# A change to a kernel

A Trainium2 kernel in raw Bass. Each change is traced through the code before it is run; then its result is given, and at the end why.

## The inputs

From the reference program:

~~~python
D_MODEL = 1024
BATCH = 1
SEQ = 256
DEPTH = 2
CTX_LEN = 256
GRID_W = 64
EPS = 1e-6
MLSTM_HEADS = 4
MLSTM_HEAD_DIM = D_MODEL // 8
MLSTM_WIDTH = MLSTM_HEADS * MLSTM_HEAD_DIM
MLSTM_CHUNK = 128
FORGET_BIAS = 4.0
SGU_GROUPS = 4
SGU_WIDTH = D_MODEL // 4
SGU_CHUNK = 128
CONV_WIDTH = D_MODEL // 4
CONV_K = 31
MIX_WIDTH = MLSTM_WIDTH + SGU_WIDTH + CONV_WIDTH
FFN_HIDDEN = int(math.ceil(8 * D_MODEL / 3 / 256)) * 256
Q_OFF = 0
K_OFF = MLSTM_WIDTH
V_OFF = 2 * MLSTM_WIDTH
O_OFF = 3 * MLSTM_WIDTH
GATE_OFF = 4 * MLSTM_WIDTH
SGU_OFF = GATE_OFF + 4 * MLSTM_HEADS
CONV_OFF = SGU_OFF + 2 * SGU_WIDTH
IN_COLS = CONV_OFF + 2 * CONV_WIDTH
HEAD_DIM = 64
N_HEADS = D_MODEL // HEAD_DIM
HEADS_A = N_HEADS // 2
HEADS_B = N_HEADS - HEADS_A
GQA_GROUP = 4
KV_A = HEADS_A // GQA_GROUP
KV_B = HEADS_B // GQA_GROUP
WINDOW = 128
Q_BLOCK = 128
HEADS_C = D_MODEL // (2 * HEAD_DIM)
FFN_HIDDEN_2 = ((8 * D_MODEL // 3 + 255) // 256) * 256
ROPE_THETA = 10000.0
NEG_INF = -1e30
def setup_inputs(seed=0):
    out = dict(first_inputs(seed))
    for name, value in second_inputs(seed + 1).items():
        if name != "x":
            out[name + "_2"] = value
    return out
def setup_inputs(seed=0):
    import zlib
    import numpy as np
    out = dict(_drawn_inputs(seed))
    spreads = {}
    factors = {'norm1_g': 5.265,
     'mlstm_g': 8.0,
     'sgu_ln_g': 8.0,
     'sgu_ln_b': 8.0,
     'sgu_b': 8.0,
     'conv_b': 8.0,
     'conv_ln_g': 8.0,
     'conv_ln_b': 8.0,
     'norm2_g': 6.511,
     'final_g': 2.76,
     'norm_mix_w_2': 8.0,
     'norm_ffn_w_2': 6.717,
     'ev_qn_a_2': 8.0,
     'ev_kn_a_2': 8.0,
     'ev_qn_b_2': 8.0,
     'ev_kn_b_2': 8.0,
     'ev_sink_a_2': 8.0,
     'od_qn_2': 8.0,
     'od_kn_2': 8.0,
     'od_lq1_2': 64.0,
     'od_lk1_2': 64.0,
     'od_lq2_2': 4.819,
     'od_lk2_2': 53.261,
     'od_subln_2': 64.0}
    for name, (base, spread) in spreads.items():
        noise = np.random.default_rng([zlib.crc32(name.encode()), seed]).standard_normal(out[name].shape)
        drawn = base * np.exp(spread * noise) if base else spread * noise
        out[name] = __import__('jax').numpy.asarray(drawn.astype(out[name].dtype))
    for name, factor in factors.items():
        out[name] = (out[name] * factor).astype(out[name].dtype)
    return out
~~~

## The kernel

This version passes the check below. Parts that the changes do not touch are left out, as marked.

~~~python
import math
import numpy as np
import concourse.bass as bass
from concourse import mybir
from concourse.alu_op_type import AluOpType as ALU
F32 = mybir.dt.float32
F32R = mybir.dt.float32r
ACT = mybir.ActivationFunctionType
AX = mybir.AxisListType
P = 128
D = 1024
KD = D // P
SEQ = 256
TOK = 2 * SEQ
TC = TOK // P
X, C = slice(0, SEQ), slice(SEQ, TOK)
EPS = 1e-6
GRID_W = 64
# ... lines 19 to 28 left out
SLOTS = 4
HUGE = 3.0e38
B_MOD, N1, N2 = 0, 48, 56
B_QKVO, B_SC, M_G, SL_G, SL_B, C_B, CL_G, CL_B, B_GATE = 64, 80, 88, 92, 94, 96, 98, 100, 102
QN_A, KN_A, QN_B, KN_B, SUB = 64, 65, 66, 67, 68
FINAL_G = 32
G_TAB, CW_TAB, L_TAB = 0, 1, (2, 3, 4, 5)
Q_T, K_T, V_T, O_T, U_T, SV_T, CA_T, CG_T = 0, 4, 8, 12, 16, 18, 20, 22
N_OUT = (TOK, SEQ, TOK, SEQ)
# ... lines 38 to 46 stand in the diff
        for part, count in parts:
            self.begin[part] = n
            self.begin[part, "end"] = n = n + count
    def at(self, part, i):
        return self.sem, self.begin[part] + i + 1
    def end(self, part):
        return self.sem, self.begin[part, "end"]
class Item:
    def __init__(self, w, row0, k, col0, c):
        self.src = w[row0:row0 + k * P, col0:col0 + c].rearrange("(k p) c -> p k c", p=P)
        self.k, self.c, self.tiles = k, c, c // P
class Plan:
# ... lines 59 to 64 stand in the diff
        A = self.A
        self.item, self.proj, self.outp, self.gu, self.down = [], {}, {}, {}, {}
        def add(*a):
            self.item.append(Item(*a))
            return len(self.item) - 1
        for L in range(4):
# ... lines 71 to 86 left out
        for it in self.item:
# ... lines 88 to 93 stand in the diff
            return nc.alloc_sbuf_tensor(name, list(shape), F32)
        self.ident, self.mean_d, self.mean_c = sb("ident", P, P), sb("mean_over_d", P, P), sb("mean_over_256", P, P)
        self.halves, self.swap = sb("mean_over_head_halves", P, P), sb("rope_swap", P, P)
        self.cos, self.sin = sb("cos", P, SEQ), sb("sin", P, SEQ)
        self.blocked, self.window = sb("blocked", P, 2, P), sb("window", P, 2, P)
        self.eps = sb("eps", P, 1)
        self.zrow, self.orow = sb("zeros_row", 64, P), sb("ones_row", 64, P)
        self.xT = sb("xT", P, KD, TOK)
        self.ring = sb("weight_slots", P, SLOTS, SLOT)
        self.w_high = nc.alloc_sbuf_tensor("weights_high", [P, 2, SLOT], F32R)
        self.w_low = nc.alloc_sbuf_tensor("weights_low", [P, 2, SLOT], F32R)
# ... lines 105 to 111 stand in the diff
        self.sgu_bb = sb("sgu_bias_rows", P, 2, 2, P)
# ... lines 113 to 120 stand in the diff
        self.SCR = SCR = 2048 + 2 * KD * TOK
        sb("arena", P, 24 * TOK + SCR + KD * TOK + 16)
        y_at = region + (24 * TOK + SCR) * 4
        scr_at = region + 24 * TOK * 4
        at = nc.alloc_sbuf_tensor_at
        self.yT = at("yT", [P, KD, TOK], F32, offset=y_at)
# ... lines 127 to 131 left out
        self.scr = at("scratch", [P, SCR], F32, offset=scr_at)
# ... lines 133 to 139 stand in the diff
        self.prod = self.scr[:, 2 * TOK:4 * TOK].rearrange("p (b n) -> p b n", b=2)
        self.gate_w = self.big[:, Q_T:Q_T + 2, :].rearrange("p a (b c) -> p (a b) c", c=P)
        yT, big = self.yT, self.big
# ... lines 143 to 160 left out
    def cut(self, at, *shapes):
        out = []
        for dims in shapes:
# ... lines 164 to 169 left out
            out.append(a)
            at += n
# ... lines 172 to 177 stand in the diff
    def signals(self):
        nc = self.nc
# ... lines 180 to 198 stand in the diff
        assert {p for p, _ in sums} == set(order)
        self.first_squared = S("first_squares_made", (0, 8))
        self.squared = S("squares_made", *((p, 8) for p in order if p != "first"))
        self.square_added = S("squares_added", *((p, 8) for p in order))
# ... lines 203 to 250 left out
        self.att_prod, self.att_out = S("attention_products", *((L, units[L]) for L in att)), S("attention_out", *((L, units[L]) for L in att))
# ... lines 252 to 269 stand in the diff
        pool.wait_ge(*m.gates_done.end(L))
        pool.memset(m.v_x[:, :, :, HD:W1], 1.0).then_inc(m.ones_set.sem, 1)
def tensor_program(m, pe):
    bank, ident, xT, yT, big = m.bank, m.ident, m.xT, m.yT, m.big
    h_high, h_low = m.h_high, m.h_low
    def mm(o, w, r, start, stop, shared=False):
        return pe.matmul(o, w, r, start=start, stop=stop, skip_group_check=shared)
    def mm3(o, w, x, start, stop):
        mm(o, w[0], x[0], start, False)
        mm(o, w[0], x[1], False, False)
        return mm(o, w[1], x[0], False, stop)
    def turn(o, a):
# ... lines 282 to 295 stand in the diff
        else:
# ... lines 297 to 305 stand in the diff
        c = slice(t * P, (t + 1) * P)
        if e >= 4:
            pe.wait_ge(*m.projected.at(L, e - 4))
# ... lines 309 to 322 stand in the diff
            projected_tile(L, e, n, lambda k: m.norm_low.at(("mix", L), 2 * k + 1))
# ... lines 324 to 337 left out
        for part in range(2):
# ... lines 339 to 393 left out
    def mlstm(L):
# ... lines 395 to 445 left out
        for e in range(10):
            if e < 8:
                weights_of(e, *units[e])
            if 1 <= e <= 8:
# ... lines 450 to 455 stand in the diff
                i = turn(bank[j][:, c * P:(c + 1) * P], m.H[:, c, j * HD:(j + 1) * HD])
            i.then_inc(m.post_turned.sem, 1)
    def mixer_out(L):
        n = N_OUT[L]
        per = n // SEQ
        for e in range(KD):
# ... lines 462 to 472 left out
# ... lines 473 to 487 stand in the diff
                    if p == 6:
                        pe.wait_ge(*m.added.at(("down", L, 0), per * (6 + 2 * t) - 1))
                    elif f >= 2:
                        pe.wait_ge(*(m.prod_made if side else m.silu_made).at(L, f - 2))
                    for k in range(KD):
                        if t == 0 and k in (0, KD // 2):
                            weights(g, k // (KD // 2))
                        if f == 0 and side == 0:
# ... lines 496 to 503 stand in the diff
        for f in range(KD):
# ... lines 505 to 516 left out
# ... lines 517 to 527 stand in the diff
# ... lines 528 to 531 left out
    def norm_rope(L, tiles, sq):
        def summed(e):
# ... lines 534 to 538 left out
        def rotated(e):
# ... lines 540 to 542 left out
            mm(bank[2 + e % 2][:, X], m.swap[:, :], big[:, tiles[e][0], X], True, True).then_inc(m.swapped.sem, 1)
        for e in range(len(tiles) + 2):
            if e < len(tiles):
# ... lines 546 to 551 stand in the diff
        def scores(e):
# ... lines 553 to 555 left out
            for a, (q, kk) in enumerate(u["maps"]):
# ... lines 557 to 561 left out
                if u["mask"] is not None:
                    at, which = u["mask"]
# ... lines 564 to 614 left out
    def odd_mixer(L):
# ... lines 616 to 626 left out
# ... lines 627 to 638 stand in the diff
        mlstm(L)
        mixer_out(L)
        if L == 1:
# ... lines 642 to 656 stand in the diff
# ... lines 657 to 675 left out
def vector_program(m, dve):
    bank, xT, yT, big, cols, rs = m.bank, m.xT, m.yT, m.big, m.cols, m.rs
    tt, ts, stt, column = dve.tensor_tensor, dve.tensor_scalar, dve.scalar_tensor_tensor, m.column
    def muladd(o, a, s, b, op0=ALU.mult, op1=ALU.add):
        return stt(out=o, in0=a, scalar=s, in1=b, op0=op0, op1=op1)
    def low_weights(g):
        it = m.item[g]
        w = it.k * it.c
        for q in range(2):
            c = slice(q * w // 2, (q + 1) * w // 2)
            dve.wait_ge(*m.high_made.at(0, 2 * g + q))
            tt(m.w_low[:, g % 2, c], m.ring[:, g % SLOTS, c], m.w_high[:, g % 2, c].bitcast(F32), ALU.subtract).then_inc(m.low_made.sem, 1)
# ... lines 688 to 727 stand in the diff
        if also:
            dve.wait_ge(*m.root.at(also, 1))
        dve.wait_ge(*m.gains.at(L, 2 * which + 1))
# ... lines 731 to 772 left out
        part = t[32 * d:32 * d + 32]
# ... lines 774 to 830 left out
    def conv_taps(L):
# ... lines 832 to 834 left out
        rows = SEQ // GRID_W
# ... lines 836 to 844 left out
        out, n, before = [], 2, [1] * len(chains_)
# ... lines 846 to 860 left out
    def conv_steps(L, taps, turn):
        for o, i_, t, before, at in taps:
            if at == turn:
                dve.wait_ge(*m.conv.at(L, before))
                muladd(o, i_, t, o).then_inc(m.conv.sem, 1)
# ... lines 866 to 878 stand in the diff
                elif e == 2:
                    gate_weights(L)
            else:
# ... lines 882 to 896 left out
                elif s in (13, 15):
# ... lines 898 to 905 stand in the diff
            layer_norm(L, 1, part, n)
    def mlstm(L):
# ... lines 908 to 970 left out
        for e in range(10):
            if e < 8:
                weights_of(e, *units[e])
            if 1 <= e <= 8:
# ... lines 975 to 980 stand in the diff
        tt(m.post_sq[:, 0:N, :], Hv, Hv, ALU.mult).then_inc(m.post_v.sem, 1)
        dve.wait_ge(*m.post_v.at(L, 0))
        dve.tensor_reduce(m.post_ms[:, 0:N], m.post_sq[:, 0:N, :], AX.X, ALU.add).then_inc(m.post_v.sem, 1)
# ... lines 984 to 988 left out
    def cut_y(L):
        n = N_OUT[L]
        for k in range(KD):
            dve.wait_ge(*m.y_high.at(L, k))
            tt(m.h_low[:, k, 0:n], yT[:, k, 0:n], m.h_high[:, k, 0:n].bitcast(F32), ALU.subtract).then_inc(m.y_low.sem, 1)
    def add_gated(part, f, b, L, gate, n):
        for v in range(n // SEQ):
            t = slice(v * SEQ, (v + 1) * SEQ)
# ... lines 997 to 1010 stand in the diff
            next_weights(gate)
# ... lines 1012 to 1020 stand in the diff
                dve.wait_ge(*m.tile_done.at(0, m.item[up].first_tile + t))
# ... lines 1022 to 1043 stand in the diff
        dve.tensor_copy(o, bank[b][:, :].rearrange("p (c q) -> p c q", c=TC)).then_inc(m.v_tokens.sem, 1)
    def norm_rope(L, tiles, gain_of, r_, t1):
# ... lines 1046 to 1050 left out
        def rotated(e):
# ... lines 1052 to 1056 left out
            tt(xx, xx, t1[:, e % 2, :], ALU.add).then_inc(m.rotated.sem, 1)
        for e in range(len(tiles) + 2):
            if 1 <= e <= len(tiles):
# ... lines 1060 to 1065 stand in the diff
        def scores(e):
# ... lines 1067 to 1158 left out
    def odd_mixer(L):
# ... lines 1160 to 1167 left out
        for k in range(KD):
# ... lines 1169 to 1171 left out
                dve.wait_ge(*m.sub_v.end(L))
# ... lines 1173 to 1210 stand in the diff
    def ln_exp_tables():
        act.preload_act_table_set("natural_log_exp_and_others")
    def high_weights(g):
        it = m.item[g]
        w = it.k * it.c
        act.wait_ge(m.slot_filled[g % SLOTS], 16 * (g // SLOTS + 1))
        if g >= 2:
            act.wait_ge(*m.tile_done.at(0, m.item[g - 2].last_tile))
        for q in range(2):
            c = slice(q * w // 2, (q + 1) * w // 2)
            F(m.w_high[:, g % 2, c], m.ring[:, g % SLOTS, c], ACT.Copy).then_inc(m.high_made.sem, 1)
# ... lines 1222 to 1235 stand in the diff
        F(yT[:, 2 + k % 4, t], xT[:, k, t], ACT.Square).then_inc(m.squared.sem, 1)
    def rstd(place, t, b=7):
        ln_exp_tables()
        act.wait_ge(*m.square_added.end(place))
        F(rs[:, t], bank[b][:, t], ACT.Ln, bias=m.eps[:, :]).then_inc(m.root.sem, 1)
        act.wait_ge(*m.root.at(place, 0))
# ... lines 1242 to 1257 stand in the diff
        act.wait_ge(*m.gates_done.end(L))
        F(g_, bank[7][0:64, :], ACT.Identity, bias=bias[0:64, :]).then_inc(m.gate_act.sem, 1)
        F(m.lf, bank[7][64:P, :], ACT.Identity, bias=bias[64:P, :]).then_inc(m.gate_act.sem, 1)
# ... lines 1261 to 1263 left out
        F(a, a, ACT.Exp, scale=-1.0).then_inc(m.gate_act.sem, 1)
        act.wait_ge(*m.gate_act.at(L, 3))
        F(a, a, ACT.Ln, bias=m.orow[:, 0:1]).then_inc(m.gate_act.sem, 1)
# ... lines 1267 to 1280 left out
    def layer_norm(L, which, part, n):
# ... lines 1282 to 1294 left out
        else:
            bias = column(L_TAB[L], (SL_B, CL_B)[which], 2)
# ... lines 1297 to 1307 left out
    def mlstm_projection(L):
        n, tab = N_OUT[L], L_TAB[L]
        normed(0, L, TOK)
# ... lines 1311 to 1322 stand in the diff
                projected_tile(L, e, f, big[:, tile, 0:n], n, bias=column(tab, B_SC + e))
# ... lines 1324 to 1330 left out
            else:
# ... lines 1332 to 1340 left out
                elif 9 <= s <= 11:
# ... lines 1342 to 1349 stand in the diff
        n = N_OUT[L]
# ... lines 1351 to 1354 left out
        for e in range(10):
# ... lines 1356 to 1359 left out
            if 1 <= e <= 8:
# ... lines 1361 to 1363 left out
                    act.wait_ge(*m.normal.at(L, (3 * ((e - 3) // 2), 3 * ((e - 3) // 2) + 1)[(e - 3) % 2]))
# ... lines 1365 to 1370 stand in the diff
        ms = m.post_ms[:, 0:nch * HEADS]
        act.wait_ge(*m.post_v.at(L, 1))
        F(ms, ms, ACT.Ln, bias=m.eps[:, :], scale=1.0 / HD).then_inc(m.post_s.sem, 1)
        act.wait_ge(*m.post_s.at(L, 4))
        F(ms, ms, ACT.Exp, scale=-0.5).then_inc(m.post_s.sem, 1)
# ... lines 1376 to 1380 left out
    def mixer_out(L):
        n = N_OUT[L]
        for e in range(KD):
            if e % 2 == 0:
# ... lines 1385 to 1392 stand in the diff
            next_weights(gate)
            for t in range(2):
                f = 2 * p + t
                local = f if p < 6 else f - 12
                if t == 1:
                    next_weights(up)
                act.wait_ge(*m.tile_done.at(0, m.item[gate].first_tile + t))
                if f >= 2:
                    act.wait_ge(*m.prod_made.at(L, f - 2))
# ... lines 1402 to 1425 stand in the diff
        down(L, 1, lambda f: square(("ffn", L), f, slice(0, n)))
        if L == 1:
            rstd("context", C, 6)
        rstd(("ffn", L), slice(0, n))
    def norm_rope(L, tiles, sq, r_, finished=None):
# ... lines 1431 to 1445 left out
        for e in range(len(tiles) + 2):
            if e < len(tiles):
                squares(e)
            if 1 <= e <= len(tiles):
# ... lines 1450 to 1455 stand in the diff
# ... lines 1456 to 1480 left out
    def even_mixer(L):
        normed(0, L, TOK)
        for e in range(12):
# ... lines 1484 to 1489 stand in the diff
                for h in range(2):
                    for half in range(2):
                        F(m.kd[64 * half:64 * half + 64, tile // 10, h, :], big[64 * h:64 * h + 64, tile, :],
                          ACT.Copy).then_inc(m.keys_spread.sem, 1)
# ... lines 1494 to 1498 left out
    def odd_mixer(L):
# ... lines 1500 to 1509 left out
        for k in range(KD):
# ... lines 1511 to 1527 stand in the diff
        cut_y(L)
        mixer_out(L)
        if L == 1:
# ... lines 1531 to 1547 stand in the diff
# ... lines 1548 to 1552 left out
def shape_constants():
# ... lines 1554 to 1557 left out
    swap = np.zeros((P, P), f)
# ... lines 1559 to 1580 left out
    rows = np.zeros((6, P, P), f)
# ... lines 1582 to 1584 left out
    for at, a in ((0, i["c"]), (8, i["c_ctx"]), (16, i["c_2"]), (24, i["c_ctx_2"]), (FINAL_G, i["final_g"])):
# ... lines 1586 to 1589 left out
        for at, a in ((B_MOD, i["b_mod"]), (N1, i["norm1_g"]), (N2, i["norm2_g"]), (M_G, i["mlstm_g"]), (SL_G, i["sgu_ln_g"]),
                      (SL_B, i["sgu_ln_b"]), (C_B, i["conv_b"]), (CL_G, i["conv_ln_g"]), (CL_B, i["conv_ln_b"])):
# ... lines 1592 to 1597 left out
        for at, a in ((B_MOD, i["mod_b_2"]), (N1, i["norm_mix_w_2"]), (N2, i["norm_ffn_w_2"])):
            put(t, at, a[l])
    for t, at, a in ((4, QN_A, "ev_qn_a_2"), (4, KN_A, "ev_kn_a_2"), (4, QN_B, "ev_qn_b_2"), (4, KN_B, "ev_kn_b_2"),
                     (5, QN_A, "od_qn_2"), (5, KN_A, "od_kn_2")):
# ... lines 1602 to 1604 left out
    halves = np.repeat(i["sgu_b"].reshape(2, 2, 2, P), 64, axis=2)
# ... lines 1606 to 1623 left out
    A = {n: nc.dram_tensor(n, a.shape, mybir.dt.from_np(a.dtype), kind="ExternalInput").ap() for n, a in arrays.items()}
# ... lines 1625 to 1629 left out
~~~

## The check

Each version is built for the chip and then run in the instruction-level simulator with its race detector on. The run must end, and the outputs must be finite and agree with the reference within bounds. A version can fail by a data race, a semaphore race, a deadlock, NaN or inf, wrong values, a read of memory that it has not written, or a refusal by the build. The simulator fills memory that was never written with NaN and refuses most reads of bytes that still belong to an earlier tile.

## Change 1, to the kernel above

~~~diff
--- before.py
+++ after.py
@@ -38,9 +38,8 @@
 N_TILES = (24, 24, 12, 24)
 STEPS = ((2, 3, 0, 1), (3, 2, 1, 0))
 G_, W_, E_, KW_ = (0, 0), (0, 64), (1, 0), (1, 64)
-MOD_PAIRS = 24
-CHAIN = 2 * KD
-EARLY = 8
+THIRD = 2048
+SIDES = 2
 class Signal:
     def __init__(self, nc, name, parts):
         self.sem, self.begin, n = nc.alloc_semaphore(name), {}, 0
@@ -59,6 +58,7 @@
     def __init__(self, nc, A, out):
         self.nc, self.A, self.out = nc, A, out
         self.items()
+        self.schedule()
         self.memory()
         self.signals()
     def items(self):
@@ -88,6 +88,32 @@
             it.first_tile = n
             n += it.tiles
             it.last_tile = n - 1
+    def schedule(self):
+        self.mod_steps, self.mod_turn, self.mod_end = {}, {}, {}
+        self.load_before = {}
+        places = [(("start", k), -1) for k in range(KD)]
+        places += [(("proj", 0, e), self.proj[0][e // 2]) for e in range(24) if e % 3 < 2]
+        for L, down0, down1 in ((0, range(0, 8, 2), range(6)), (2, (0, 4), ())):
+            if L == 2:
+                places += [(("mlstm", 1, e), self.proj[1][-1]) for e in range(1, 9)]
+                places += [(("proj", 2, e), self.proj[2][e // 2]) for e in range(1, 12, 2)]
+                places += [(("rope", 2, e), self.proj[2][-1]) for e in (0, 4)]
+            places += [(("hidden", L, f), self.gu[L, f // 2][1]) for f in range(12)]
+            places += [(("down", L, 0, f), self.down[L, 0][f]) for f in down0]
+            places += [(("hidden", L, f), self.gu[L, f // 2][1]) for f in range(12, 22)]
+            places += [(("down", L, 1, f), self.down[L, 1][f]) for f in down1]
+        assert len(places) == 4 * 3 * KD
+        for s, (place, g) in enumerate(places):
+            self.mod_steps.setdefault(place, []).append(s)
+            if s + SIDES < len(places) and s + SIDES >= KD:
+                before = g + 6 if g >= 0 else SLOTS
+                self.load_before.setdefault(before, []).append(s + SIDES)
+            if s % KD == KD - 1:
+                self.mod_end[place] = s // KD
+        turns = [("proj", 0, 11), ("proj", 0, 23), ("hidden", 0, 8), ("down", 0, 0, 7), ("hidden", 0, 20), ("down", 0, 1, 6),
+                 ("mlstm", 1, 9), ("rope", 2, 8), ("hidden", 2, 8), ("hidden", 2, 14), ("down", 2, 1, 0)]
+        for third, place in enumerate(turns):
+            self.mod_turn[place] = third + 1
     def memory(self):
         nc = self.nc
         def sb(name, *shape):
@@ -105,7 +131,7 @@
         self.cols = sb("parameter_columns", P, 6, P)
         self.mods = sb("modulation", P, 4, 2, 48)
         self.coef = sb("norm_gains", P, 2, 2, KD)
-        self.cvec = sb("condition_vectors", P, 2, KD, 2)
+        self.cvec = sb("condition_vectors", P, KD, 32)
         self.sgu_wT = sb("sgu_wT", P, 2, 4, P)
         self.gate_raw = sb("gate_weights_raw", P, 2, KD, 16)
         self.evac_scale = sb("projection_scales", P, 16)
@@ -113,8 +139,7 @@
         self.sinks, self.nsinks = sb("sinks", P, 8), sb("minus_sinks", P, 8)
         self.lams = sb("lambda", P, 8)
         self.rs = sb("rstd", P, TOK)
-        self.side = sb("modulation_slots", P, 2, KD, 256)
-        self.ones = sb("ones", P, 1)
+        self.side = sb("modulation_slots", P, SIDES, THIRD)
         self.decay = sb("state_decay", P, 2, TC, HEADS)
         self.carried_m, self.minus_end_m = sb("carried_maximum", 64, 5), sb("minus_maximum_at_end", 64, 4)
         region = nc.sbuf_base + (-nc.sbuf_base) % 64
@@ -133,7 +158,6 @@
         self.h_high = at("input_high", [P, KD, TOK], F32R, offset=scr_at + 2048 * 4)
         self.h_low = at("input_low", [P, KD, TOK], F32R, offset=scr_at + (2048 + KD * TOK) * 4)
         self.bank = [nc.alloc_psum_tensor(f"bank{b}", [P, 512], F32) for b in range(8)]
-        self.acc = [self.rs[:, X], self.rs[:, C]]
         self.lamv = self.big[:, 0, 0:5 * HEAD_DIM].rearrange("p (n q) -> p n q", n=5)
         self.t_ = self.yT[:, 0:2, :]
         self.silu = self.scr[:, 0:2 * TOK].rearrange("p (b n) -> p b n", b=2)
@@ -172,6 +196,10 @@
         return out
     def column(self, table, at, n=1):
         return self.cols[:, table, at:at + n]
+    def mod_bank(self, third):
+        return self.bank[(4, 5, 4, 5, 4, 5, 4, 4, 4, 5, 4, 5)[third]]
+    def mod_rows(self, third):
+        return self.scr[:, 0:TOK] if third == 0 else self.rs[:, :]
     def parts(self, g):
         it = self.item[g]
         return [w[:, g % 2, 0:it.k * it.c].rearrange("p (k c) -> p k c", k=it.k) for w in (self.w_high, self.w_low)]
@@ -180,19 +208,19 @@
         def S(name, *parts):
             return Signal(nc, name, parts)
         layers = range(4)
-        self.columns_in, self.input_in = S("columns_loaded", (0, 16)), S("input_loaded", (0, 32))
-        self.tables_in, self.context_in = S("tables_loaded", (0, 12 * 16)), S("next_context_loaded", (0, 16))
+        self.columns_in, self.input_in = S("columns_loaded", (0, 32)), S("input_loaded", (0, 32))
+        self.tables_in, self.context_in = S("tables_loaded", (0, 11 * 16)), S("next_context_loaded", (0, 16))
         self.slot_filled = [nc.alloc_semaphore(f"weight_slot_filled{s}") for s in range(SLOTS)]
-        self.side_filled = [nc.alloc_semaphore(f"modulation_slot_filled{s}") for s in range(2)]
+        self.side_filled = [nc.alloc_semaphore(f"modulation_slot_filled{s}") for s in range(SIDES)]
         self.stored = nc.alloc_semaphore("stored")
         self.high_made, self.low_made = S("weight_halves_high", (0, 2 * len(self.item))), S("weight_halves_low", (0, 2 * len(self.item)))
         self.tile_done = S("weight_tile_multiplied", (0, self.item[-1].last_tile + 1))
         self.consts, self.conditions = S("constants_set", (0, 8)), S("conditions_activated", (0, 4))
         self.params_v, self.lam_exp = S("parameters_derived", (0, 9)), S("lambda_exponents", (0, 2))
-        self.chain, self.summed = S("modulation_chain_steps", *((l, CHAIN * MOD_PAIRS) for l in layers)), S(
-            "modulation_pairs_summed", *((l, MOD_PAIRS) for l in layers))
-        self.biased, self.gains = S("modulation_pairs_biased", *((l, MOD_PAIRS) for l in layers)), S(
-            "norm_gains_made", *((l, 4) for l in layers))
+        self.stepped, self.mod_out, self.mod_turned = S("modulation_steps_multiplied", (0, 96)), S("modulation_rows_out", (0, 12)), S(
+            "modulation_turned", (0, 12))
+        self.biased, self.gains = S("modulation_thirds_biased", *((l, 3) for l in layers)), S(
+            "norm_gains_made", (0, 4), (1, 4), (2, 4), (3, 4))
         sums = [("first", 8), *[x for L in layers for x in (
             (("out", L), 8), *(() if L == 3 else ((("ffn", L), 8),)), *(((("context", 8), ("final", 8))) if L == 1 else ()))]]
         order = ["first", ("out", 0), ("ffn", 0), ("out", 1), "context", ("ffn", 1), "final", ("out", 2), ("ffn", 2), ("out", 3)]
@@ -252,18 +280,28 @@
         self.sub_v, self.sub_s = S("sub_norm_steps", (3, 10)), S("sub_norm_root", (3, 1))
         self.o_turned, self.o_scaled = S("attention_out_turned", (2, 8), (3, 8)), S("attention_out_scaled", (3, 8))
 def sync_program(m, sp):
-    for t, src in ((m.xT[:, :, X], "p_x"), (m.xT[:, :, C], "p_ctx")):
-        sp.dma_start(t, m.A[src]).then_inc(m.input_in.sem, 16)
-    for dst, name in ((m.sgu_wT, "p_sgu_wT"), (m.gate_raw, "p_gate_weights"), (m.sgu_bb, "p_sgu_bias_rows"), (m.sinks, "p_sinks"),
-                      (m.ident, "k_ident"), (m.halves, "k_halves"), (m.swap, "k_swap"), (m.cos, "k_cos"), (m.sin, "k_sin"),
-                      (m.blocked, "k_blocked"), (m.window, "k_window")):
-        sp.dma_start(dst[tuple([slice(None)] * len(dst.shape))], m.A[name]).then_inc(m.tables_in.sem, 16)
-    sp.dma_start(m.lamv[:, 0:4, :], m.A["p_lambda_vectors"]).then_inc(m.tables_in.sem, 16)
-    for g, it in enumerate(m.item):
+    def step(s):
+        third, k = divmod(s, KD)
+        w = (m.A["w_mod"], m.A["mod_w_2"])[third // 6][third // 3 % 2]
+        if s >= SIDES:
+            sp.wait_ge(*m.stepped.at(0, s - SIDES))
+        at = THIRD * (third % 3)
+        sp.dma_start(m.side[:, s % SIDES, :], w[k * P:(k + 1) * P, at:at + THIRD]).then_inc(m.side_filled[s % SIDES], 16)
+    def weights(g):
+        it = m.item[g]
         if g >= SLOTS:
             sp.wait_ge(*m.low_made.at(0, 2 * (g - SLOTS) + 1))
         s = g % SLOTS
         sp.dma_start(m.ring[:, s, 0:it.k * it.c].rearrange("p (k c) -> p k c", k=it.k), it.src).then_inc(m.slot_filled[s], 16)
+    for s in range(SIDES):
+        step(s)
+    weights(0)
+    for s in range(SIDES, KD):
+        step(s)
+    for g in range(1, len(m.item)):
+        for s in m.load_before.get(g, ()):
+            step(s)
+        weights(g)
 def pool_program(m, pool):
     for L in range(2):
         pool.wait_ge(*m.tile_done.at(0, m.item[m.proj[L][-1]].last_tile))
@@ -282,14 +320,28 @@
         return pe.transpose(o, a, ident[0:a.shape[0], 0:a.shape[0]])
     def weights(g, half):
         pe.wait_ge(*m.low_made.at(0, 2 * g + half))
-    def sums(l4, q):
-        pe.wait_ge(*m.chain.at(l4, CHAIN * (q + 1) - 1))
-        if q >= 2:
-            pe.wait_ge(*m.biased.at(l4, q - 2))
-        for t in range(2):
-            for v in range(2):
-                i = mm(bank[4 + q % 2][:, 2 * t + v:2 * t + v + 1], m.acc[v][:, t * P:(t + 1) * P], m.ones[:, :], True, True)
-        i.then_inc(m.summed.sem, 1)
+    def mod_step(s):
+        third, k = divmod(s, KD)
+        pe.wait_ge(m.side_filled[s % SIDES], 16 * (s // SIDES + 1))
+        if k == 0:
+            pe.wait_ge(*m.conditions.at(0, 3 if third >= 6 else 1))
+            if third >= 2:
+                pe.wait_ge(*m.biased.at(0, third - (1 if third in (7, 8) else 2)))
+        for j in range(4):
+            i = mm(m.mod_bank(third)[32 * j:32 * j + 32, :], m.cvec[:, k, :], m.side[:, s % SIDES, 512 * j:512 * j + 512], k == 0, k == KD - 1)
+        i.then_inc(m.stepped.sem, 1)
+    def mod_turn(third):
+        picked = ident[:, :].rearrange("p (j r) -> p j r", j=4)[:, :, 0:2]
+        rows = m.mod_rows(third)
+        pe.wait_ge(*m.mod_out.at(0, third))
+        for c in range(4):
+            i = mm(m.mod_bank(third)[:, 8 * c:8 * c + 8].rearrange("p (j v) -> p j v", j=4), rows[:, c * P:(c + 1) * P], picked, True, True)
+        i.then_inc(m.mod_turned.sem, 1)
+    def modulate(*place):
+        if place in m.mod_turn:
+            mod_turn(m.mod_turn[place])
+        for s in m.mod_steps.get(place, ()):
+            mod_step(s)
     def add_square(place, k, t, b=7):
         if place == "first":
             pe.wait_ge(*m.first_squared.at(0, k))
@@ -297,9 +349,6 @@
             pe.wait_ge(*m.squared.at(place, k))
         slot = (m.slot_of[place] + k) % 4
         mm(bank[b][:, t], m.mean_d[:, :], yT[:, 2 + slot, t], k == 0, k == KD - 1).then_inc(m.square_added.sem, 1)
-    def modulation_step(s):
-        if s % 3 == 2:
-            sums(0, EARLY + s // 3)
     def projected_tile(L, e, n, ready):
         g, t = m.proj[L][e // 2], e % 2
         hi, lo = m.parts(g)
@@ -309,14 +358,11 @@
         for k in range(KD):
             if t == 0 and k in (0, KD // 2):
                 weights(g, k // (KD // 2))
-            if L == 0 and k == KD // 2 and 2 * e < 3 * (MOD_PAIRS - EARLY):
-                modulation_step(2 * e)
             if e == 0:
                 pe.wait_ge(*ready(k))
             i = mm3(bank[e % 4][:, 0:n], (hi[:, k, c], lo[:, k, c]), (h_high[:, k, 0:n], h_low[:, k, 0:n]), k == 0, k == KD - 1)
         i.then_inc(m.tile_done.sem, 1)
-        if L == 0 and 2 * e + 1 < 3 * (MOD_PAIRS - EARLY):
-            modulation_step(2 * e + 1)
+        modulate("proj", L, e)
     def mlstm_projection(L):
         n = N_OUT[L]
         for e in range(8):
@@ -450,6 +496,7 @@
                 states_of(e - 1, *units[e - 1])
             if 2 <= e:
                 output_of(e - 2, *units[e - 2])
+            modulate("mlstm", L, e)
         pe.wait_ge(*m.post_v.end(L))
         for j in range(HEADS):
             for c in range(nch):
@@ -473,15 +520,15 @@
             i.then_inc(m.tile_done.sem, 1)
             if e:
                 add_square(("out", L), e - 1, slice(0, n))
+            modulate("out", L, e)
         add_square(("out", L), KD - 1, slice(0, n))
-    def hidden(L, pairs, l4):
+    def hidden(L, pairs):
         n = N_OUT[L]
         per = n // SEQ
         for p in pairs:
             gate, up = m.gu[L, p]
             for t in range(2):
                 f, c = 2 * p + t, slice(t * P, (t + 1) * P)
-                qs = () if l4 is None else (20 + 2 * t, 21 + 2 * t) if p == 10 else (f,)
                 for side, g in enumerate((gate, up)):
                     hi, lo = m.parts(g)
                     b = bank[2 * t + side]
@@ -496,8 +543,7 @@
                             pe.wait_ge(*m.norm_low.at(("ffn", L), per * (k + 1) - 1))
                         i = mm3(b[:, 0:n], (hi[:, k, c], lo[:, k, c]), (h_high[:, k, 0:n], h_low[:, k, 0:n]), k == 0, k == KD - 1)
                     i.then_inc(m.tile_done.sem, 1)
-                    for q in qs[:-1] if side == 0 else qs[-1:]:
-                        sums(l4, q)
+                modulate("hidden", L, f)
     def down(L, part, place):
         n, nk, tile0 = N_OUT[L], (12, 10)[part], 12 * part
         per = n // SEQ
@@ -517,11 +563,12 @@
             i.then_inc(m.tile_done.sem, 1)
             if place and f:
                 add_square(place, f - 1, slice(0, n))
-    def feed_forward(L, l4):
+            modulate("down", L, part, f)
+    def feed_forward(L):
         n = N_OUT[L]
-        hidden(L, range(6), l4)
+        hidden(L, range(6))
         down(L, 0, None)
-        hidden(L, range(6, 11), l4)
+        hidden(L, range(6, 11))
         down(L, 1, ("ffn", L) if L < 3 else None)
         if L < 3:
             add_square(("ffn", L), KD - 1, slice(0, n))
@@ -546,6 +593,7 @@
                 summed(e)
             if 2 <= e:
                 rotated(e - 2)
+            modulate("rope", L, e)
     def attend(L, units, Pb, PT, width):
         s_banks, t_banks, o_banks = (0, 1, 2, 7), (3, 4), (5, 6)
         maps = len(units[0]["maps"])
@@ -627,12 +675,13 @@
         pe.wait_ge(*m.sub_v.end(L))
         from_tokens(L, m.od_o, 2)
     pe.wait_ge(*m.consts.end(0))
-    for q in range(EARLY):
-        if q == 4:
-            pe.wait_ge(*m.input_in.end(0))
-            for k in range(KD):
-                add_square("first", k, slice(0, TOK))
-        sums(0, q)
+    for k in range(KD):
+        mod_step(k)
+        if 2 <= k < 6:
+            for q in range(2):
+                add_square("first", 2 * (k - 2) + q, slice(0, TOK))
+    pe.wait_ge(*m.columns_in.end(0))
+    mod_turn(0)
     pe.wait_ge(*m.tables_in.end(0))
     for L in range(2):
         mlstm_projection(L)
@@ -642,15 +691,15 @@
             pe.wait_ge(*m.context_in.end(0))
             for k in range(KD):
                 add_square("context", k, C, 6)
-        feed_forward(L, (1, 2)[L])
+        feed_forward(L)
     for k in range(KD):
         add_square("final", k, X, 5)
     even_mixer(2)
     mixer_out(2)
-    feed_forward(2, 3)
+    feed_forward(2)
     odd_mixer(3)
     mixer_out(3)
-    feed_forward(3, None)
+    feed_forward(3)
 def even_tiles(m):
     return [(t, TOK) for t in (4, 0, 1, 2, 3, 10, 6, 7, 8, 9)]
 def odd_tiles(m):
@@ -688,40 +737,21 @@
     def next_weights(g):
         if g + 1 < len(m.item):
             low_weights(g + 1)
-    def chains(l4, q):
-        blk, p = l4 // 2, l4 * MOD_PAIRS + q
-        dve.wait_ge(m.side_filled[p % 2], 16 * (p // 2 + 1))
-        if p:
-            dve.wait_ge(*m.summed.at(0, p - 1))
-        w = m.side[:, p % 2, :, :]
-        for k in range(KD):
-            for v in range(2):
-                c = m.cvec[:, blk, k, v:v + 1]
-                if k:
-                    dve.wait_ge(*m.chain.at(0, CHAIN * p + 2 * (k - 1) + v))
-                    i = muladd(m.acc[v], w[:, k, :], c, m.acc[v])
-                else:
-                    i = ts(m.acc[v], w[:, k, :], c, None, ALU.mult)
-                i.then_inc(m.chain.sem, 1)
-    def bias(l4, q):
-        dve.wait_ge(*m.summed.at(l4, q))
-        o = m.mods[:, l4, :, 2 * q:2 * q + 2].rearrange("p v t -> p t v")
-        b = cols[:, L_TAB[l4], B_MOD + 2 * q:B_MOD + 2 * q + 2].unsqueeze(2).to_broadcast([P, 2, 2])
-        tt(o, bank[4 + q % 2][:, 0:4].rearrange("p (t v) -> p t v", t=2), b, ALU.add).then_inc(m.biased.sem, 1)
+    def bias(third):
+        l4, at = third // 3, 16 * (third % 3)
+        dve.wait_ge(*m.mod_turned.at(0, third))
+        o = m.mods[:, l4, :, at:at + 16].rearrange("p v (j c) -> p c j v", j=4)
+        b = cols[:, L_TAB[l4], B_MOD + at:B_MOD + at + 16].rearrange("p (j c) -> p c j", j=4).unsqueeze(3).to_broadcast([P, 4, 4, 2])
+        tt(o, m.mod_bank(third)[:, 0:32].rearrange("p (c j v) -> p c j v", c=4, j=4), b, ALU.add).then_inc(m.biased.sem, 1)
+    def modulate(*place):
+        if place in m.mod_turn:
+            bias(m.mod_turn[place])
     def gains(l4, which):
         at, s = ((N1, 8), (N2, 32))[which]
-        dve.wait_ge(*m.biased.at(l4, EARLY - 1 if which == 0 else MOD_PAIRS - 1))
+        dve.wait_ge(*m.biased.at(l4, 2 * which))
         for v in range(2):
             muladd(m.coef[:, which, v, :], m.mods[:, l4, v, s:s + KD], 1.0, column(L_TAB[l4], at, KD), ALU.add,
                    ALU.mult).then_inc(m.gains.sem, 1)
-    def modulation_step(s):
-        q = EARLY + s // 3
-        if s % 3 == 0:
-            chains(0, q)
-        elif s % 3 == 2:
-            bias(0, q)
-            if q == MOD_PAIRS - 1:
-                gains(0, 1)
     def normed(which, L, n, place, also=None):
         part, per = (("mix", "ffn")[which], L), n // SEQ
         dve.wait_ge(*m.root.at(place, 1))
@@ -866,13 +896,10 @@
     def mlstm_projection(L):
         n = N_OUT[L]
         normed(0, L, TOK, "first" if L == 0 else ("ffn", 0))
-        early = 3 * (MOD_PAIRS - EARLY) if L == 0 else 0
         taps = conv_taps(L)
         for e in range(24):
             if e % 2 == 0:
                 next_weights(m.proj[L][e // 2])
-            if 2 * e < early:
-                modulation_step(2 * e)
             if e < 8:
                 if e == 1 and L == 0:
                     rest_of_parameters()
@@ -898,8 +925,7 @@
                     spatial_gating(L, (s - 13) // 2, n)
                 if s < 10:
                     conv_steps(L, taps, s)
-            if 2 * e + 1 < early:
-                modulation_step(2 * e + 1)
+            modulate("proj", L, e)
             if e == 7:
                 conv_first(L, n)
         for part in range(2):
@@ -975,6 +1001,7 @@
                 states_of(e - 1, *units[e - 1])
             if 2 <= e:
                 output_of(e - 2, *units[e - 2])
+            modulate("mlstm", L, e)
         N = nch * HEADS
         Hv = m.H.rearrange("p c (h q) -> p (c h) q", h=HEADS)[:, 0:N, :]
         dve.wait_ge(*m.normal.end(L))
@@ -997,14 +1024,17 @@
             muladd(xT[:, f, t], b[:, t], m.mods[:, L, v, gate + f:gate + f + 1], xT[:, f, t]).then_inc(m.added.sem, 1)
     def mixer_out(L):
         n = N_OUT[L]
-        dve.wait_ge(*m.biased.end(L))
+        dve.wait_ge(*m.biased.at(L, 1))
         for e in range(KD):
             g = m.outp[L][e // 2]
             if e % 2 == 0:
                 next_weights(g)
             dve.wait_ge(*m.tile_done.at(0, m.item[g].first_tile + e % 2))
             add_gated(("out", L), e, bank[e % 4], L, 16, n)
-    def hidden(L, pairs, l4):
+            modulate("out", L, e)
+            if e == KD - 2 and L in (0, 2):
+                gains(L, 1)
+    def hidden(L, pairs):
         n = N_OUT[L]
         for p in pairs:
             gate, up = m.gu[L, p]
@@ -1012,9 +1042,6 @@
             for t in range(2):
                 f = 2 * p + t
                 local = f if p < 6 else f - 12
-                qs = () if l4 is None else (20 + 2 * t, 21 + 2 * t) if p == 10 else (f,)
-                for q in qs:
-                    chains(l4, q)
                 if t == 1:
                     next_weights(up)
                 dve.wait_ge(*m.silu_made.at(L, f))
@@ -1022,22 +1049,23 @@
                 tt(m.prod[:, t, 0:n], m.silu[:, t, 0:n], bank[2 * t + 1][:, 0:n], ALU.mult).then_inc(m.prod_made.sem, 1)
                 dve.wait_ge(*m.hid_high.at(L, f))
                 tt(m.a_low[:, local, 0:n], m.prod[:, t, 0:n], m.a_high[:, local, 0:n].bitcast(F32), ALU.subtract).then_inc(m.hid_low.sem, 1)
-                for q in qs:
-                    bias(l4, q)
+                modulate("hidden", L, f)
     def down(L, part):
         for f in range(KD):
             g = m.down[L, part][f]
             next_weights(g)
             dve.wait_ge(*m.tile_done.at(0, m.item[g].last_tile))
             add_gated(("down", L, part), f, bank[f % 4], L, 40, N_OUT[L])
-    def feed_forward(L, l4):
+            modulate("down", L, part, f)
+            if part and f == KD - 2 and L < 3:
+                gains(L + 1, 0)
+                if L in (0, 2):
+                    gains(L + 1, 1)
+    def feed_forward(L):
         normed(1, L, N_OUT[L], ("out", L))
-        hidden(L, range(6), l4)
+        hidden(L, range(6))
         down(L, 0)
-        hidden(L, range(6, 11), l4)
-        if l4 is not None:
-            gains(l4, 0)
-            gains(l4, 1)
+        hidden(L, range(6, 11))
         down(L, 1)
     def to_tokens(L, i, o, b):
         dve.wait_ge(*m.v_turned.at(L, i))
@@ -1060,6 +1088,7 @@
                 scaled(e - 1)
             if 2 <= e:
                 rotated(e - 2)
+            modulate("rope", L, e)
     def attend(L, units, Pb, PT, st, width):
         maps = len(units[0]["maps"])
         s_banks, t_banks, o_banks = (0, 1, 2, 7), (3, 4), (5, 6)
@@ -1173,38 +1202,35 @@
             ts(i_, bank[4 + k % 4][:, X], column(L_TAB[L], SUB), 1.0 - LAM_INIT, ALU.mult, ALU.mult).then_inc(m.o_scaled.sem, 1)
             dve.wait_ge(*m.y_high.at(L, k))
             tt(m.h_low[:, k, X], i_, m.h_high[:, k, X].bitcast(F32), ALU.subtract).then_inc(m.y_low.sem, 1)
-    for t, value in ((m.mean_d, 1.0 / D), (m.mean_c, 1.0 / 256), (m.eps, EPS), (m.zrow, 0.0), (m.orow, 1.0), (m.ones, 1.0),
+    for t, value in ((m.mean_d, 1.0 / D), (m.mean_c, 1.0 / 256), (m.eps, EPS), (m.zrow, 0.0), (m.orow, 1.0), (m.cvec, 0.0),
                      (m.evac_scale, 1.0)):
-        dve.memset(t[:, :], value).then_inc(m.consts.sem, 1)
+        dve.memset(t[tuple([slice(None)] * len(t.shape))], value).then_inc(m.consts.sem, 1)
     dve.wait_ge(*m.consts.at(0, 6))
     dve.memset(m.evac_scale[:, K_T:K_T + 4], HD ** -0.5).then_inc(m.consts.sem, 1)
-    dve.wait_ge(*m.conditions.end(0))
-    for q in range(EARLY):
-        chains(0, q)
-        if q == 4:
-            dve.wait_ge(*m.input_in.end(0))
-            for k in range(KD):
-                if k >= 4:
-                    dve.wait_ge(*m.square_added.at("first", k - 4))
-                tt(yT[:, 2 + k % 4, :], xT[:, k, :], xT[:, k, :], ALU.mult).then_inc(m.first_squared.sem, 1)
-        bias(0, q)
+    dve.wait_ge(*m.input_in.end(0))
+    for k in range(KD):
+        if k >= 4:
+            dve.wait_ge(*m.square_added.at("first", k - 4))
+        tt(yT[:, 2 + k % 4, :], xT[:, k, :], xT[:, k, :], ALU.mult).then_inc(m.first_squared.sem, 1)
+    low_weights(0)
+    dve.wait_ge(*m.columns_in.end(0))
+    bias(0)
     gains(0, 0)
-    low_weights(0)
     for L in range(2):
         mlstm_projection(L)
         mlstm(L)
         cut_y(L)
         mixer_out(L)
-        feed_forward(L, (1, 2)[L])
+        feed_forward(L)
     dve.wait_ge(*m.root.at(("ffn", 1), 1))
     for k in range(KD):
         muladd(xT[:, k, X], xT[:, k, X], column(G_TAB, FINAL_G + k), rs[:, X], ALU.mult, ALU.mult).then_inc(m.final_scaled.sem, 1)
     even_mixer(2)
     mixer_out(2)
-    feed_forward(2, 3)
+    feed_forward(2)
     odd_mixer(3)
     mixer_out(3)
-    feed_forward(3, None)
+    feed_forward(3)
 def scalar_program(m, act):
     bank, xT, yT, big, cols, rs = m.bank, m.xT, m.yT, m.big, m.cols, m.rs
     F, column = act.activation, m.column
@@ -1222,14 +1248,17 @@
     def next_weights(g):
         if g + 1 < len(m.item):
             high_weights(g + 1)
-    def fetch(l4, q):
-        if q >= MOD_PAIRS:
+    def condition(blk):
+        for v in range(2):
+            F(m.cvec[:, :, v], column(G_TAB, 16 * blk + 8 * v, KD), ACT.Silu).then_inc(m.conditions.sem, 1)
+    def modulate(*place):
+        if place not in m.mod_end:
             return
-        w, p = (m.A["w_mod"], m.A["mod_w_2"])[l4 // 2][l4 % 2], l4 * MOD_PAIRS + q
-        if p >= 2:
-            act.wait_ge(*m.chain.at(0, CHAIN * (p - 1) - 1))
-        src = w[:, 256 * q:256 * q + 256].rearrange("(k p) c -> p k c", p=P)
-        act.dma_start(m.side[:, p % 2, :, :], src).then_inc(m.side_filled[p % 2], 16)
+        third = m.mod_end[place]
+        act.wait_ge(*m.stepped.at(0, KD * third + KD - 1))
+        F(m.mod_rows(third), m.mod_bank(third)[:, :], ACT.Copy).then_inc(m.mod_out.sem, 1)
+        if third == 5:
+            condition(1)
     def square(place, k, t):
         if k >= 4:
             act.wait_ge(*m.square_added.at(place, k - 4))
@@ -1242,16 +1271,13 @@
         F(rs[:, t], rs[:, t], ACT.Exp, scale=-0.5).then_inc(m.root.sem, 1)
     def normed(which, L, n):
         part, per = (("mix", "ffn")[which], L), n // SEQ
-        act.wait_ge(*m.biased.at(L, EARLY - 1 if which == 0 else MOD_PAIRS - 1))
+        act.wait_ge(*m.biased.at(L, 2 * which))
         for i in range(KD * per):
             k, v = i // per, i % per
             t = slice(v * SEQ, (v + 1) * SEQ)
             act.wait_ge(*m.norm_t.at(part, i))
             F(m.h_high[:, k, t], m.t_[:, k % 2, t], ACT.Identity,
               bias=m.mods[:, L, v, 24 * which + k:24 * which + k + 1]).then_inc(m.norm_high.sem, 1)
-    def modulation_step(s):
-        if s % 3 == 2:
-            fetch(0, EARLY + s // 3 + 2)
     def gate_activations(L):
         ln_exp_tables()
         g_, a, bias = m.r1[0:64, :], m.r2[0:64, :], column(L_TAB[L], B_GATE)
@@ -1311,12 +1337,9 @@
         if L == 1:
             act.wait_ge(*m.norm_low.end(("mix", 1)))
             act.dma_start(xT[:, :, C], m.A["p_ctx_2"]).then_inc(m.context_in.sem, 16)
-        early = 3 * (MOD_PAIRS - EARLY) if L == 0 else 0
         for e in range(24):
             if e % 2 == 0:
                 next_weights(m.proj[L][e // 2])
-            if 2 * e < early:
-                modulation_step(2 * e)
             if e < 8:
                 tile = U_T + e
                 f = ACT.Gelu_apprx_tanh if tile < CA_T else ACT.Identity if tile < CG_T else ACT.Sigmoid
@@ -1342,8 +1365,7 @@
                     layer_norm(L, 0, s - 9, n)
                 elif s in (12, 14):
                     sgu_tokens(L, (s - 12) // 2, n)
-            if 2 * e + 1 < early:
-                modulation_step(2 * e + 1)
+            modulate("proj", L, e)
         for part in range(3):
             layer_norm(L, 1, part, n)
     def mlstm(L):
@@ -1365,6 +1387,7 @@
                 for q in range(nch // 2):
                     i = F(m.hx[:, d, 2 * q:2 * q + 2, :], bank[3 + q][:, 0:2 * W1].rearrange("p (c q) -> p c q", c=2), ACT.Copy)
                 i.then_inc(m.intra_out.sem, 1)
+            modulate("mlstm", L, e)
         for j in range(HEADS):
             F(big[:, O_T + j, 0:n], big[:, O_T + j, 0:n], ACT.Sigmoid).then_inc(m.post_s.sem, 1)
         ln_exp_tables()
@@ -1385,8 +1408,9 @@
                 next_weights(m.outp[L][e // 2])
             act.wait_ge(*m.added.at(("out", L), (n // SEQ) * (e + 1) - 1))
             square(("out", L), e, slice(0, n))
+            modulate("out", L, e)
         rstd(("out", L), slice(0, n))
-    def hidden(L, pairs, l4):
+    def hidden(L, pairs):
         n = N_OUT[L]
         for p in pairs:
             gate, up = m.gu[L, p]
@@ -1402,24 +1426,20 @@
                 F(m.silu[:, t, 0:n], bank[2 * t][:, 0:n], ACT.Silu).then_inc(m.silu_made.sem, 1)
                 act.wait_ge(*m.prod_made.at(L, f))
                 F(m.a_high[:, local, 0:n], m.prod[:, t, 0:n], ACT.Copy).then_inc(m.hid_high.sem, 1)
-                if l4 is not None:
-                    for q in (20 + 2 * t, 21 + 2 * t) if p == 10 else (f,):
-                        fetch(l4, q + 2)
+                modulate("hidden", L, f)
     def down(L, part, after=None):
         for f in range(KD):
             next_weights(m.down[L, part][f])
             if after:
                 act.wait_ge(*m.added.at(("down", L, part), (N_OUT[L] // SEQ) * (f + 1) - 1))
                 after(f)
-    def feed_forward(L, l4):
+            modulate("down", L, part, f)
+    def feed_forward(L):
         n = N_OUT[L]
         normed(1, L, n)
-        if l4 is not None:
-            fetch(l4, 0)
-            fetch(l4, 1)
-        hidden(L, range(6), l4)
+        hidden(L, range(6))
         down(L, 0)
-        hidden(L, range(6, 11), l4)
+        hidden(L, range(6, 11))
         if L == 3:
             down(L, 1, lambda f: act.dma_start(m.out[:, f, :], xT[:, f, X]).then_inc(m.stored, 16))
             return
@@ -1450,6 +1470,7 @@
                 root(e - 1)
             if 2 <= e and finished:
                 finished(e - 2, tiles[e - 2][0])
+            modulate("rope", L, e)
     def attend(L, units, Pb, PT, st):
         maps = len(units[0]["maps"])
         s_banks = (0, 1, 2, 7)
@@ -1484,6 +1505,7 @@
             if e % 2 == 0:
                 next_weights(m.proj[L][e // 2])
             projected_tile(L, e, ACT.Copy, big[:, e, :], TOK)
+            modulate("proj", L, e)
         def spread_keys(e, tile):
             if tile in (4, 10):
                 act.wait_ge(*m.rotated.at(L, 3 * e + 2))
@@ -1511,17 +1533,20 @@
             act.wait_ge(*m.o_scaled.at(L, k))
             F(m.h_high[:, k, X], m.scr[:, (k % 4) * SEQ:(k % 4 + 1) * SEQ], ACT.Copy).then_inc(m.y_high.sem, 1)
     act.dma_start(cols[:, :, :], m.A["p_columns"]).then_inc(m.columns_in.sem, 16)
-    for q in range(2):
-        fetch(0, q)
+    act.dma_start(m.ident[:, :], m.A["k_ident"]).then_inc(m.columns_in.sem, 16)
+    for t, src in ((xT[:, :, X], "p_x"), (xT[:, :, C], "p_ctx")):
+        act.dma_start(t, m.A[src]).then_inc(m.input_in.sem, 16)
+    for dst, name in ((m.gate_raw, "p_gate_weights"), (m.sgu_wT, "p_sgu_wT"), (m.sgu_bb, "p_sgu_bias_rows"), (m.sinks, "p_sinks"),
+                      (m.halves, "k_halves"), (m.swap, "k_swap"), (m.cos, "k_cos"), (m.sin, "k_sin"),
+                      (m.blocked, "k_blocked"), (m.window, "k_window")):
+        act.dma_start(dst[tuple([slice(None)] * len(dst.shape))], m.A[name]).then_inc(m.tables_in.sem, 16)
+    act.dma_start(m.lamv[:, 0:4, :], m.A["p_lambda_vectors"]).then_inc(m.tables_in.sem, 16)
     act.wait_ge(*m.columns_in.end(0))
-    for blk in range(2):
-        for v in range(2):
-            F(m.cvec[:, blk, :, v], column(G_TAB, 16 * blk + 8 * v, KD), ACT.Silu).then_inc(m.conditions.sem, 1)
-    for q in range(EARLY):
-        fetch(0, q + 2)
-    act.wait_ge(*m.summed.at(0, EARLY - 1))
+    act.wait_ge(*m.consts.at(0, 5))
+    condition(0)
     rstd("first", slice(0, TOK))
     high_weights(0)
+    modulate("start", KD - 1)
     for L in range(2):
         mlstm_projection(L)
         mlstm(L)
@@ -1531,17 +1556,17 @@
             act.wait_ge(*m.context_in.end(0))
             for k in range(KD):
                 square("context", k, C)
-        feed_forward(L, (1, 2)[L])
+        feed_forward(L)
     for k in range(KD):
         act.wait_ge(*m.final_scaled.at(0, k))
         square("final", k, X)
     rstd("final", X, 5)
     even_mixer(2)
     mixer_out(2)
-    feed_forward(2, 3)
+    feed_forward(2)
     odd_mixer(3)
     mixer_out(3)
-    feed_forward(3, None)
+    feed_forward(3)
     act.wait_ge(m.stored, KD * 16)
 def program(nc, A, out):
     m = Plan(nc, A, out)
~~~

### Trace

1. The diff in order.
- Constants: `MOD_PAIRS`, `CHAIN`, `EARLY` go; `THIRD = 2048`, `SIDES = 2` come.
- `schedule()`: 96 modulation steps, their load points, copy-outs and turns.
- Memory: `cvec` becomes [P, 8, 32], `side` [P, 2, 2048]; `ones` and `acc` go; `mod_bank` uses banks 4/5, `mod_rows` uses `scr` or `rs`.
- Signals: `columns_in` 32, `tables_in` 11*16, `stepped` 96, `mod_out` and `mod_turned` 12, `biased` 3 per layer.
- Queues: the sync queue loads steps and weights; the initial tables move to the scalar queue.
- Tensor: `mod_step`, `mod_turn`. Vector: `bias(third)`, moved `gains`. Scalar: `condition`, copy-out.

2. Count of places. Start gives 8; `e % 3 < 2` over 24 gives 16. Layer 0 gives 12+4+10+6 = 32. Layer 2 gives 8+6+2+12+2+10 = 40. The sum is 96, so the assertion holds. Third ends: start 7; proj 0 at 10 and 22; hidden 0 at 7; down(0,0) at 6; hidden 0 at 19; down(0,1) at 5; mlstm 1 at 8; rope 4; hidden 2 at 7 and 13; hidden 2 at 21. The turns are 11, 23, 8, 7, 20, 6, 9, 8, 8, 14, down(2,1,0), each in a later place than its end.

3. Arithmetic of a step. `cvec[:, k, :]` is [128,32], `side[..., 512*j:...]` is [128,512], and the output is partitions 32j..32j+31 of one 2 KiB bank. Could `start` in one j clear another's group? The Trainium skill on PSUM gives the zero region as bank × written quadrants, so the four groups are separate. Start partitions 0/32/64/96 are legal column tiles. Columns 2..31 of `cvec` are zero from the memset, so all 128 rows are written and finite.

4. Arithmetic of a turn. `picked` selects rows 32j+v. Output column 8c+2j+v holds modulation column 512j+128c+m, that is parameter tile 4j+c. `bias` writes `"p v (j c) -> p c j v"` and reads the bias column in the same order. Indices match. The four turn matmuls all start, none accumulates, and clearing bits leaves data. Each output or bias operand has three free dimensions, within the 3-D pattern of tensor_tensor.

5. First-use writers. The `cvec` memset is the sixth in the tuple, and the scalar engine waits `consts.at(0, 5)`, count 6. The count of `consts` stays 7+1 = 8. `columns_in` has two DMAs, and the tensor engine waits its end before `mod_turn(0)` uses `ident`. Ten tables plus `lamv` give 11*16. `input_in` is still two DMAs and is awaited in full. `conditions` indices 1 and 3 cover two writes each; `condition(1)` follows `stepped` 47 and step 48 waits for it, so `cvec` is neither overwritten early nor read stale.

6. Bank reuse. Banks are 4,5,4,5,4,5,4,4,4,5,4,5. Third 2 waits `biased` 0; third 6 waits 4; thirds 7 and 8 wait 6 and 7; third 9 waits 7, past third 5; third 10 waits 8, third 11 waits 9. Every reuse follows the bias read. Is bank 4 free in `mlstm(1)`? `hx` reads `bank[3 + q]` for q in `range(nch // 2)`; with N_OUT 256, nch is 2 and only bank 3 is read. Attention uses bank 4 only after rope turn 8, and vector work after `bias(8)` precedes the rotated tiles it needs. The sum bank in `norm_rope` stands in left-out lines; the swap is in 2 and 3.

7. The row buffer `rs`. Third 1 is written after `stepped` 15; the tensor engine waited for every `norm_low` before that, after the vector reads of `rs`. Third 6 is read at down(0,1,6), and `rstd(("ffn",0))` waits the last `square_added`, issued later on the tensor queue, whose matmuls complete in program order. Each new copy-out waits a step issued after the previous turn. Third 0 uses `scr[:, 0:512]` because `rs` holds the first rstd; later users follow `biased` 0. Other uses of `rs` inside `mlstm(1)` or rope 2 are not in the printed lines.

8. Load queue, first trips. Steps 0 and 1 load, then weights 0, then steps 2..7 with waits `stepped` 0..5. Steps 8 and 9 come before weights 4. Step 8 waits step 6, which needs no weights. Vector squares, scalar `rstd`, `high_weights(0)` and `modulate("start", 7)` then run, and the turn and `bias(0)` follow. No cycle.

9. Middle trip. Step 15 follows step 13 (proj 0 e=7, g=3), loaded before weights 9. Weights 8 need `low_made` of item 4, issued at e=6; step 15 is used at e=10. In general weights g' need compute through item g'-6, and any step due there is queued no later than that item's load plus 6, hence before weights g'.
Jump: step 26 waits step 24 in hidden(0,0), ahead of weights 23, while items through 18 suffice. For mlstm 1 the loads precede weights `proj[1][-1]+6`, which themselves wait until after mlstm. Last: step 95 waits 93 and is ahead of later down weights. Closed.

10. Cross-engine cycles at copy-outs. Rope 4: the tensor engine finishes `summed(4)` and `rotated(2)` before the step; those need scalar `squares(4)` and `root(2)`, issued earlier. Proj 10: evacuation precedes the wait. Down(0,0,6): `next_weights` precedes it. mlstm 8: only units 7 and 6 are used, whose scalar work is at earlier or equal e by the printed lags.

11. Mods and gains. Mix norm needs columns 0..15, third 0. The mix gate is 16..23, and `biased.at(L, 1)` covers it. FFN scale 32..39 and gate 40..47 need third 2; does the vector engine still wait for it? `gains(L, 1)` waits `biased.at(L, 2)` before the FFN in every layer: mixer_out(0), down(0,1,6), mixer_out(2), down(2,1,6). The gains order 0,0,1,1,2,2,3,3 matches its semaphore parts.

12. Space. `side` stays 16384 bytes. `cvec` grows from 128 to 1024 and `ones` leaves, so growth is below 900 bytes. The full sum cannot be formed, since `SLOT` and the base are left out; the arena is large, so some build risk stays.

13. Weighing. No printed line gives a certain failure. The riskiest new access is the scalar write of `rs` and the bank 4 accumulation inside `mlstm(1)`; the write is ordered by `act.wait_ge(*m.stepped.at(0, KD * third + KD - 1))`, and bank 4 by `biased.at(0, third - 1)`. The forecast is that the version passes, with leftover risk in hidden uses of `rs` and in space.

Verdict before the run: it passes the check (chance of passing: 77 in 100).

### Result

The version passed the check. It also gave the right result on a Trainium2 chip.

## Why change 1 passed

A near version deadlocked:

~~~text
DeadlockException: Deadlock detected!
simulate(): machine quiescent with 40 timeline(s) still parked — deadlock:
  core 0 I-16510: parked on SemWait { wait: SyncWait { sync_type: semaphore, id: 120, ant_name: Some("modulation_turned"), wait_mode: sem_ge_imm, wait_value: Some(11), wait_reg: None }, receive_overhead_ns: 7 }
  core 0 I-19649: parked on SemWait { wait: SyncWait { sync_type: semaphore, id: 118, ant_name: Some("modulation_steps_multiplied"), wait_mode: sem_ge_imm, wait_value: Some(88), wait_reg: None }, receive_overhead_ns: 8 }
[cut]
~~~

From that version to this one:

~~~diff
--- before.py
+++ after.py
@@ -112,5 +112,5 @@
                 self.mod_end[place] = s // KD
         turns = [("proj", 0, 11), ("proj", 0, 23), ("hidden", 0, 8), ("down", 0, 0, 7), ("hidden", 0, 20), ("down", 0, 1, 6),
-                 ("mlstm", 1, 9), ("rope", 2, 8), ("hidden", 2, 8), ("hidden", 2, 13), ("down", 2, 1, 0)]
+                 ("mlstm", 1, 9), ("rope", 2, 8), ("hidden", 2, 8), ("hidden", 2, 14), ("down", 2, 1, 0)]
         for third, place in enumerate(turns):
             self.mod_turn[place] = third + 1
~~~

The delicate place is the turn table. On the tensor queue, `modulate` calls `mod_turn` before it issues that place's `mod_step`s. The turn waits for `mod_out`, which the scalar engine increments only after the third's last step. A turn must therefore stand at a later place than that step.

Third 10 has steps 80 to 87: four at hidden 8 to 11, two at `down(2, 0)` f 0 and 4, and two at hidden 12 and 13. Step 87 is at `("hidden", 2, 13)`. The passing line puts turn 10 at `("hidden", 2, 14)`.

The near version put it at 13. The tensor queue would then wait for `mod_out` of third 10 ahead of step 87. The scalar copy-out waits for `stepped` of 8*10 + 7, a count of 88, the value in the printed wait on `modulation_steps_multiplied`; the sync queue's load of step 89 waits for the same count, and both wait on step 87. The vector `bias(10)` waits for count 11, the printed wait on `modulation_turned`. The tensor queue's own wait is in the cut part, so its place in the cycle comes from the code.

The deciding rule is the code's: one queue issues the turn before the step that the turn depends on. The passing version ran clean in the simulator and gave the right result on the chip; the near version has no chip run.

The trace in hindsight. The forecast was right. Step 2 decided it: it puts the end of third 10 at hidden 13 and its turn at 14, and finds each turn "in a later place than its end". It did not spell out that `modulate` turns before it steps, which makes an equal place fatal. 

Step 13 named `rs` and bank 4 as the riskiest access, whereas the near version broke at the turn table. Step 6's `nch` of 2, step 9's item numbers and step 7's users of `rs` rest on left-out lines. The pass removes the open doubts about space at build and about hidden uses of `rs` in the simulated run.

To carry over. When a hand-written table places a consumer on the same in-order queue as its producer steps, compute each group's last step and check that the consumer's place is strictly later, or that the shared place issues the steps first.
